# A change to a kernel

A Trainium2 kernel in raw Bass. Each change is traced through the code before it is run; then its result is given, and at the end why.

## The inputs

From the reference program:

~~~python
D_MODEL = 1024
BATCH = 1
SEQ = 256
DEPTH = 2
DEC_BATCH = 1
DEC_SEQ = 1024
PAST_LEN = 256
GRID_W = 64
N_EVEN = (DEPTH + 1) // 2
N_ODD = DEPTH // 2
A_WIDTH = D_MODEL // 2
A_GROUPS = 4
A_GROUP_DIM = A_WIDTH // A_GROUPS
CHUNK = 128
B_HEADS = 4
B_DK = (D_MODEL // 2) // B_HEADS
B_DV = (D_MODEL // 2) // B_HEADS
RET_CHUNK = 128
ROPE_BASE = 10000.0
ROPE_PAIRS_AXIS = B_DK // 4
POOL_WINDOWS = (2, 4, 8, 16)
POOL_GROUPS = len(POOL_WINDOWS)
POOL_DIM = D_MODEL // POOL_GROUPS
D_FF = 4 * D_MODEL
EPS = 1e-6
QK_W = B_HEADS * B_DK
V_W = B_HEADS * B_DV
IN_SPLITS = (A_WIDTH, 2 * A_WIDTH, 2 * A_WIDTH + QK_W, 2 * A_WIDTH + 2 * QK_W,
             2 * A_WIDTH + 2 * QK_W + V_W, 2 * A_WIDTH + 2 * QK_W + 2 * V_W)
IN_WIDTH = 2 * A_WIDTH + 2 * QK_W + 3 * V_W
OUT_WIDTH = A_WIDTH + V_W
kernel_name = "hybrid_gmlp_retention_pool_diffusion_step"
_drawn_inputs = setup_inputs
def setup_inputs(seed: int = 0) -> dict:
    key = jax.random.key(seed)
    ks = jax.random.split(key, 24)
    f32 = jnp.float32
    nrm = lambda k, shape, s: jax.random.normal(k, shape, f32) * s
    gammas = 1.0 - 2.0 ** (-5.0 - jnp.arange(B_HEADS, dtype=f32))
    decay_base = jnp.log(-jnp.log(gammas))
    return {
        "x_prompt": nrm(ks[0], (BATCH, SEQ, D_MODEL), 1.0),
        "x_sample": nrm(ks[1], (DEC_BATCH, DEC_SEQ, D_MODEL), 1.0),
        "state_ret": nrm(ks[2], (DEC_BATCH, N_EVEN, 2, B_HEADS, B_DK, B_DV), 0.5),
        "c": nrm(ks[3], (DEC_BATCH, D_MODEL), 1.0),
        "c_ctx": nrm(ks[4], (D_MODEL,), 1.0),
        "ada_w": nrm(ks[5], (DEPTH, D_MODEL, 6 * D_MODEL), 0.5 * D_MODEL ** -0.5),
        "ada_b": nrm(ks[6], (DEPTH, 6 * D_MODEL), 0.01),
        "norm_mix": 1.0 + nrm(ks[7], (DEPTH, D_MODEL), 0.05),
        "norm_mlp": 1.0 + nrm(ks[8], (DEPTH, D_MODEL), 0.05),
        "mlp_w1": nrm(ks[9], (DEPTH, D_MODEL, D_FF), D_MODEL ** -0.5),
        "mlp_w2": nrm(ks[10], (DEPTH, D_FF, D_MODEL), D_FF ** -0.5),
        "ev_w_in": nrm(ks[11], (N_EVEN, D_MODEL, IN_WIDTH), D_MODEL ** -0.5),
        "ev_w_s": nrm(ks[12], (N_EVEN, A_GROUPS, CHUNK, CHUNK), CHUNK ** -0.5),
        "ev_b_s": 1.0 + nrm(ks[13], (N_EVEN, A_GROUPS, CHUNK), 0.1),
        "ev_vnorm": 1.0 + nrm(ks[14], (N_EVEN, A_GROUPS, A_GROUP_DIM), 0.05),
        "ev_decay": decay_base[None, None, :] + nrm(ks[15], (N_EVEN, 2, B_HEADS), 0.1),
        "ev_w_out": nrm(ks[16], (N_EVEN, OUT_WIDTH, D_MODEL), OUT_WIDTH ** -0.5),
        "od_w_pool": nrm(ks[17], (N_ODD, POOL_GROUPS, POOL_DIM, POOL_DIM), POOL_DIM ** -0.5),
        "od_pool_scale": 1.0 + nrm(ks[18], (N_ODD, D_MODEL), 0.1),
        "final_norm": 1.0 + nrm(ks[19], (D_MODEL,), 0.05),
    }
def setup_inputs(seed=0):
    import zlib
    import numpy as np
    out = dict(_drawn_inputs(seed))
    spreads = {}
    factors = {'ev_b_s': 3.946,
     'ev_vnorm': 7.988,
     'state_ret': 2.749,
     'norm_mlp': 2.959,
     'od_pool_scale': 3.259}
    for name, (base, spread) in spreads.items():
        noise = np.random.default_rng([zlib.crc32(name.encode()), seed]).standard_normal(out[name].shape)
        drawn = base * np.exp(spread * noise) if base else spread * noise
        out[name] = __import__('jax').numpy.asarray(drawn.astype(out[name].dtype))
    for name, factor in factors.items():
        out[name] = (out[name] * factor).astype(out[name].dtype)
    return out
~~~

## The kernel

This version passes the check below. Parts that the changes do not touch are left out, as marked.

~~~python
import numpy as np
import concourse.bass as bass
from concourse import mybir
F32 = mybir.dt.float32
F32R = mybir.dt.float32r
ALU = mybir.AluOpType
ACT = mybir.ActivationFunctionType
P = 128
D = 1024
DT = D // P
SAMPLE, PROMPT = 1024, 256
T = SAMPLE + PROMPT
NT = T // P
NS = SAMPLE // P
HEADS = 4
HW = HEADS * P
F = 4096
UC = 256
NCH = F // UC
HT = UC // P
NMOD = 6 * DT
# ... lines 22 to 24 left out
PW = SAMPLE + PROMPT + 4 * PADW
TB = [(0, 512, 1), (512, 512, 1), (1024, 256, 0)]
# ... lines 27 to 34 stand in the diff
U_OUT = N_IN
N_OUT = D // UC
U_MLP = [U_OUT + N_OUT, U_OUT + N_OUT + 2 * NCH + 1]
# ... lines 38 to 45 stand in the diff
def add_numbers(order):
# ... lines 47 to 54 left out
ADDS = [add_numbers(o) for o in NORM_ORDER]
# ... lines 56 to 61 left out
def after(eng, sem, n):
    if isinstance(n, int) and n <= 0:
        return
    eng.wait_ge(sem, n)
def build(nc, ctx, x_prompt, x_sample, state_ret, c, c_ctx, ada_w, ada_b, norm_mix, norm_mlp, mlp_w1, mlp_w2,
          ev_w_in, ev_w_s, ev_b_s, ev_vnorm, ev_decay, ev_w_out, od_w_pool, od_pool_scale, final_norm,
          small_const, pos_const, rope_const, y_prompt, y_sample, new_state):
    KB = 1024
    base = (nc.sbuf_base + 31) // 32 * 32
    def at(name, kb, shape, dt=F32):
        return nc.alloc_sbuf_tensor_at(name, shape, dt, offset=base + int(kb * KB))
    A_H, A_L, A_X, A_M, A_E, A_R0, A_R1, A_ST, A_AD, A_C = 0, 40, 80, 120, 140, 160, 176, 192, 200, 204
    hH = at("hH", A_H, [P, DT, T], F32R)
    hL = at("hL", A_L, [P, DT, T], F32R)
    X = at("X", A_X, [P, DT, T])
    midH = at("midH", A_M, [P, HT, T], F32R)
    midL = at("midL", A_M + 10, [P, HT, T], F32R)
    ringH = [at(f"ringH{i}", a, [P, 2048], F32R) for i, a in enumerate((A_R0, A_R1))]
    ringL = [at(f"ringL{i}", a + 8, [P, 2048], F32R) for i, a in enumerate((A_R0, A_R1))]
    stage = at("stage", A_ST, [P, 2048])
# ... lines 82 to 86 left out
    ada0 = [at(f"ada0_{i}", a, [P, DT, UC]) for i, a in enumerate([A_L + 8 * j for j in range(5)]
                                                                   + [A_M, A_M + 8, A_R1])]
# ... lines 89 to 94 stand in the diff
    ga = [at(f"ga{i}", A_E + 4 + 2 * i, [P, 512]) for i in range(2)]
    gaH = [at(f"gaH{i}", A_E + 8 + 2 * i, [P, 512], F32R) for i in range(2)]
# ... lines 97 to 99 left out
    qk = at("qk", A_X, [P, 2 * HEADS, T])
    rope = at("rope", A_M, [P, 2, SAMPLE])
    swap = [at(f"swap{i}", A_M + 8 + 4 * i, [P, SAMPLE]) for i in range(2)]
# ... lines 103 to 111 left out
    off = [A_C]
    def small(name, shape):
        n = int(np.prod(shape[1:])) * 4
        t = at(name, off[0], shape)
        off[0] += ((n + 31) // 32 * 32) / KB
        return t
    csm = small("csm", [P, P + 2 + 64])
    ident = csm[:, 0:P]
# ... lines 120 to 122 left out
    sc2 = small("sc2", [P, DT, 2])
    mod = small("mod", [P, 2, NMOD, 2])
    gain = [small(f"gain{q}", [P, DT, 2]) for q in range(4)]
    gpool = small("gpool", [P, DT, 2])
    eps_t = small("eps_t", [P, 1])
    dec = small("dec", [P, 8])
# ... lines 129 to 153 stand in the diff
    g_dram = nc.dram_tensor("gate_spill", [4, P, NT, UC], F32, kind="Internal").ap()
# ... lines 155 to 162 left out
            x_prompt[0].rearrange("(n p) d -> p n d", p=P)]
# ... lines 164 to 175 stand in the diff
    in_mm, in_ev, ws_in, ws_mm, ws_ev = sem("in_mm"), sem("in_ev"), sem("ws_in"), sem("ws_mm"), sem("ws_ev")
    v_bn, v_stat, v_sd, v_rstd, v_norm = sem("v_bn"), sem("v_stat"), sem("v_sd"), sem("v_rstd"), sem("v_norm")
    sp_mm, t_ok, a_ok, a_hi, a_lo, a_spilled = (sem("sp_mm"), sem("t_ok"), sem("a_ok"), sem("a_hi"), sem("a_lo"),
                                                sem("a_spilled", 2))
    rope_in, swap_in, rot_s, rot_c, rot_ok, gate_out = (sem("rope_in"), sem("swap_in", 2), sem("rot_s"), sem("rot_c"),
                                                        sem("rot_ok"), sem("gate_out"))
    pos_in, tab_exp, tab_ok, state_in, zero_ok = sem("pos_in"), sem("tab_exp"), sem("tab_ok"), sem("state_in"), sem("zero_ok")
    s_out, s_back, a_pr, a_sum = sem("s_out", 2), sem("s_back", 2), sem("a_pr"), sem("a_sum")
    kt_mm, kx_ok, kv_mm, s_ok, new_out = sem("kt_mm"), sem("kx_ok"), sem("kv_mm"), sem("s_ok"), sem("new_out")
    sc_mm, pt_ok, qd_ok, y_mm, y_bn, y_stat = sem("sc_mm"), sem("pt_ok"), sem("qd_ok"), sem("y_mm"), sem("y_bn"), sem("y_stat")
# ... lines 186 to 196 left out
        t0, w, _ = TB[tb]
        return slice(t0, t0 + w)
    def pair_pass(out, w_hi_ap, w_lo_ap, m_hi_ap, m_lo_ap, first, last, weights_moving=False):
        if weights_moving:
            terms = ((m_hi_ap, w_hi_ap), (m_hi_ap, w_lo_ap), (m_lo_ap, w_hi_ap))
        else:
            terms = ((w_hi_ap, m_hi_ap), (w_hi_ap, m_lo_ap), (w_lo_ap, m_hi_ap))
        for n, (a, b) in enumerate(terms):
            mm = nc.tensor.matmul(out, a, b, start=first and n == 0, stop=last and n == 2)
        return mm
# ... lines 207 to 209 left out
        return (bank[6], bank[5], bank[4])[tb] if q in TURN else (bank[6], bank[0], bank[1])[tb]
# ... lines 211 to 214 left out
    def xn_done(tb, d):
        return ((xn_ok, xn_v)[d % 2], 4 * tb + d // 2 + 1)
    def xn_total(q):
# ... lines 218 to 224 stand in the diff
            return (out_mm, NTB * HT * (U - 2 - U_OUT + 1))
        if U == U_POOL:
# ... lines 227 to 232 left out
    def _(sp):
        def raw(U, view, split=DT):
            after(sp, w_lo, U)
            sp.dma_start(stage[:, :].rearrange("p (k n) -> p k n", k=split), view).then_inc(w_raw, 16)
        def raw_static(U):
            if U < U_OUT:
                raw(U, win_v[:, :, IN_UNITS[U][2]:IN_UNITS[U][2] + UC])
            elif U < U_MLP[0]:
                raw(U, wout_v[:, :, (U - U_OUT) * UC:(U - U_OUT + 1) * UC])
            elif U == U_POOL:
                raw(U, wpool_v)
            else:
                l = 1 if U > U_POOL else 0
                raw_mlp(l, (U - U_MLP[l]) // 2, (U - U_MLP[l]) % 2)
# ... lines 247 to 252 left out
        def ada_tile(n, l, col):
            after(sp, a_sum, n)
            sp.dma_start(ada_st[:, :, :], ada_v[l][:, :, bass.ds(col, P)]).then_inc(a_raw, 16)
        for tb in range(NTB):
            n0, n1 = TB[tb][0] // P, (TB[tb][0] + TB[tb][1]) // P
            sp.dma_start(xtok[:, n0:n1, :], x_in[tb]).then_inc(x_loaded[tb], 16)
        for i in range(8):
            sp.dma_start(ada0[i][:, :, :], ada_v[0][:, :, i * UC:(i + 1) * UC]).then_inc(ada0_in[i], 16)
        raw_static(0)
# ... lines 262 to 284 stand in the diff
                        sp.wait_ge(a_hi, i + 1)
# ... lines 286 to 288 left out
                if IN_UNITS[v][1] == 1:
                    sp.wait_ge(sp_mm, 2 * NTB * HT)
                    sp.dma_start(rope[:, :, :], rope_const).then_inc(rope_in, 16)
            if v == 8:
# ... lines 293 to 299 stand in the diff
                for d in range(2):
# ... lines 301 to 340 left out
        if 4 * 2 + 2 >= NT:
            sp.wait_ge(qd_ok, 16)
            sp.dma_start(X[:, :, cols(1)], x_dram[:, :, cols(1)]).then_inc(x_back, 16)
# ... lines 344 to 354 stand in the diff
            next1()
            ada_tile(n0 + 2, 1, col + 2 * P)
# ... lines 357 to 370 left out
    def _(act):
# ... lines 372 to 425 left out
        for i in range(GRP):
            square(0, i)
            if i == 2 * DT - 1:
# ... lines 429 to 436 stand in the diff
                if ui == 0 and g in (0, 4, 8):
                    apply_hi(0, g // 4)
                if ui == 10 and g == 1:
# ... lines 440 to 443 left out
                                                     scale=ned[:, 4 * (a % 2) + h:4 * (a % 2) + h + 1])
# ... lines 445 to 451 stand in the diff
                    elif kind == "val":
                        if half == 0 and g == 0:
# ... lines 454 to 461 left out
                else:
# ... lines 463 to 471 left out
                    else:
                        if kind == "q" and half == 0 and g == 0:
                            act.wait_ge(x_spilled, 16)
                        hd = (HEADS if kind == "k" else 0) + HT * half + f
                        ev = nc.scalar.activation(qk[:, hd, cols(tb)], src, ACT.Copy,
# ... lines 477 to 494 stand in the diff
                gates += 1
# ... lines 496 to 521 left out
        def mlp(l, ch, first=False, last=False):
# ... lines 523 to 591 left out
    def _(pool):
        def split_lo(U, slot=None):
            slot = U % 2 if slot is None else slot
            pool.wait_ge(w_hi, U + 1)
            nc.gpsimd.tensor_tensor(ringL[slot][:, :], stage[:, :], ringH[slot][:, :].bitcast(F32),
                                    ALU.subtract).then_inc(w_lo, 1)
        def add_square(q, i):
            t, d = NORM_ORDER[q][i]
            add = ADDS[q][(t, d)]
            if add is None:
                return
            pool.wait_ge(sq_ok, GRP * q + i + 1)
            after(pool, sum_add, ADDS_PER_NORM * q + add)
            nc.gpsimd.tensor_tensor(acc2[q % 2][:, cols(t)], acc2[q % 2][:, cols(t)], sq_b[add % 2][:, 0:TB[t][1]], ALU.add).then_inc(sum_add, 1)
# ... lines 606 to 612 left out
        def ada_product(n, pr):
            pool.wait_ge(a_raw, 16 * (n + 1))
            pool.wait_ge(silu_ok, 1)
            c0, c1 = (sc2[:, :, i].unsqueeze(2).to_broadcast([P, DT, P]) for i in range(2))
            nc.gpsimd.tensor_tensor(ada_pr[pr][:, :, :], ada_st[:, :, :], c0, ALU.mult).then_inc(a_pr, 1)
            nc.gpsimd.tensor_tensor(ada_st[:, :, :], ada_st[:, :, :], c1, ALU.mult).then_inc(a_pr, 1)
# ... lines 619 to 622 left out
        pool.wait_ge(xt_mm, GRP)
        for tb in range(NTB):
            pool.wait_ge(rstd_ok, tb + 1)
# ... lines 626 to 639 stand in the diff
                    pool.wait_ge(a_ok, i + 1)
                    after(pool, a_spilled[i % 2], 32 * (i // 2))
                    nc.gpsimd.tensor_copy(gaH[i % 2][:, 0:w], ga[i % 2][:, 0:w]).then_inc(a_hi, 1)
# ... lines 643 to 653 stand in the diff
                    nc.gpsimd.affine_select(out=tab[:, a, :, :], in_=tab[:, a, :, :], compare_op=ALU.is_ge, fill=0.0,
                                            base=0, pattern=[[0, HEADS], [sign, P]], channel_multiplier=-sign).then_inc(tab_ok, 1)
# ... lines 656 to 662 left out
        for k in range(NT + 2):
# ... lines 664 to 669 left out
            if n >= 0:
# ... lines 671 to 673 left out
                nc.gpsimd.tensor_tensor(y1, y1, gt[n % 2][:, 1, :, :].rearrange("p a n -> p (a n)"), ALU.mult).then_inc(gm_b, 1)
                pool.wait_ge(gm_b, n + 1)
# ... lines 676 to 684 stand in the diff
            if first:
                for tb in range(NTB):
                    apply_xn(2 * l + 1, tb)
            if first:
# ... lines 689 to 700 stand in the diff
        mlp(0, 0, first=True)
# ... lines 702 to 739 left out
    def _(dve):
        V = nc.vector
# ... lines 742 to 744 left out
        def gains(q, dst=None):
            l, m = q // 2, q % 2
            v0 = (32 if m else 16) + DT * l
# ... lines 748 to 755 stand in the diff
        def apply(q, tb):
# ... lines 757 to 759 left out
            for d in range(DT + 1):
# ... lines 761 to 771 left out
                if d > 0:
                    i = GRP * TURN[q] + DT * tb + d - 1
                    dve.wait_ge(h_hi, i + 1)
# ... lines 775 to 792 stand in the diff
        V.tensor_copy(vec[:, :], bank[5][:, 0:68]).then_inc(vec_ev, 1)
        dve.wait_ge(vec_mm, 2)
        V.tensor_copy(adab[:, :], bank[4][:, 0:2 * NMOD]).then_inc(vec_ev, 1)
        for i, (t, d) in enumerate(BY_BLOCK):
            dve.wait_ge(xt_mm, i + 1)
            V.tensor_copy(X[:, d, cols(t)], bank[i % 4][:, 0:TB[t][1]]).then_inc(xt_ev, 1)
        for tb in range(NTB):
            rstd(0, tb)
# ... lines 801 to 822 stand in the diff
                e = V.bn_stats(vst[:, 4 * n + g, :], vtok[:, n, g * P:(g + 1) * P])
# ... lines 824 to 831 left out
        for n in range(NT):
            for g in range(4):
                a, j = vtok[:, n, g * P:(g + 1) * P], 4 * n + g
                e = V.tensor_scalar(a, a, vmv[:, j, 0:1], vmv[:, j, 1:2], ALU.subtract, ALU.mult)
# ... lines 836 to 842 stand in the diff
                dve.wait_ge(sp_mm, i + 1)
                after(dve, a_lo, i - 1)
                chunks = dict(c=w // P)
                V.scalar_tensor_tensor(out=ga[i % 2][:, 0:w].rearrange("p (c i) -> p c i", **chunks),
                                       in0=bank[4 + i % 2][:, 0:w].rearrange("p (c i) -> p c i", **chunks),
                                       scalar=vec[:, 64 + g:65 + g],
# ... lines 849 to 869 stand in the diff
# ... lines 870 to 888 left out
        for k in range(NT + 3):
# ... lines 890 to 907 left out
            if 0 <= n < NT:
# ... lines 909 to 921 left out
                V.scalar_tensor_tensor(out=rnm[n % 2][:, :], in0=rmv[n % 2][:, :, 0], scalar=-1.0, in1=rmv[n % 2][:, :, 1],
                                       op0=ALU.mult, op1=ALU.mult).then_inc(y_nmr, 1)
        dve.wait_ge(x_back, 16 * NTB)
# ... lines 925 to 930 stand in the diff
                dve.wait_ge(mid_hi[l], n0 + g + 1)
# ... lines 932 to 938 left out
            for g in range(NTB * HT):
# ... lines 940 to 943 left out
                V.tensor_tensor(r, r, r, ALU.mult).then_inc(sqr_ok[l], 1)
                if g > 0:
# ... lines 946 to 955 stand in the diff
# ... lines 956 to 961 left out
# ... lines 962 to 969 stand in the diff
# ... lines 970 to 1005 left out
        for t, d in BY_BLOCK:
            V.scalar_tensor_tensor(out=yT[:, d, cols(t)], in0=X[:, d, cols(t)], scalar=vec[:, 48 + d:49 + d],
                                   in1=acc2[0][:, cols(t)], op0=ALU.mult, op1=ALU.mult).then_inc(yt_ok, 1)
        for n in range(NT):
            dve.wait_ge(yt_mm, 2 * n + 2)
# ... lines 1011 to 1024 stand in the diff
            pe.wait_ge(sum_add, ADDS_PER_NORM * q + need)
            nc.tensor.matmul(total_bank(q, tb)[:, 0:TB[tb][1]], ones[:, :], acc2[q % 2][:, cols(tb)], start=True, stop=True).then_inc(sum_mm, 1)
# ... lines 1027 to 1030 left out
        for tb in range(NTB):
            pe.wait_ge(x_loaded[tb], 16)
            n0 = TB[tb][0] // P
            for d in range(DT):
                i = DT * tb + d
                after(pe, xt_ev, i - 3)
# ... lines 1037 to 1051 stand in the diff
                n = RSTEPS[st][d]
# ... lines 1053 to 1058 left out
        def state_values(st):
            j = ADVANCE.index(st)
            for d in range(2):
# ... lines 1062 to 1066 left out
                for h in range(HEADS):
# ... lines 1068 to 1092 stand in the diff
                        ts = slice(g * P, (g + 1) * P)
# ... lines 1094 to 1101 left out
                if kind == "u":
# ... lines 1103 to 1110 left out
                    mm.then_inc(sp_mm, 1)
                if ui in R_UNITS and g % 2 == 1 and g // 2 < len(R_UNITS[ui]) and R_UNITS[ui][g // 2] in ADVANCE:
# ... lines 1113 to 1124 stand in the diff
                pe.wait_ge(ws_ev, 1)
        pe.wait_ge(in_ev, G)
# ... lines 1127 to 1154 left out
        G = 0
        for u in range(N_OUT):
# ... lines 1157 to 1159 left out
            for g in range(NTB * HT):
# ... lines 1161 to 1163 left out
                for k in order:
                    if G == 0 and k == 0:
                        pe.wait_ge(a_back, 32)
                    mm = pair_pass(bank[G % 4][:, 0:TB[tb][1]], wH[:, k, fs], wL[:, k, fs], hH[:, k, cols(tb)],
# ... lines 1168 to 1173 stand in the diff
            UA, n0 = U_MLP[l] + 2 * ch, NTB * HT * ch
# ... lines 1175 to 1186 left out
            for tb in range(1 if first else 0, NTB):
                if first:
                    pe.wait_ge(h_lo, GRP * (l + 1) + DT * (tb + 1))
                for f in range(HT):
                    g = HT * tb + f
                    after(pe, relu_ok[l], n0 + g - 1)
                    for k in range(DT):
# ... lines 1194 to 1204 stand in the diff
                for d in range(DT):
                    i = DT * tb + d
                    after(pe, m2_ev[l], GRP * ch + i - 3)
                    for k in range(HT):
# ... lines 1209 to 1217 stand in the diff
        with pe.Fori(1, NCH - 1) as ch:
# ... lines 1219 to 1221 left out
        wH, wL = (r[U_POOL % 2][:, :].rearrange("p (k n) -> p k n", k=DT) for r in (ringH, ringL))
        for i, (tb, d) in enumerate(BY_PAIR):
# ... lines 1224 to 1231 left out
        for tb in range(NTB):
# ... lines 1233 to 1251 left out
    small = np.ones((P, P + 2 + 64), np.float32)
# ... lines 1253 to 1268 left out
    rope = np.stack([np.concatenate([cos, cos]), np.concatenate([-sin, sin])], axis=1).astype(np.float32)
# ... lines 1270 to 1286 left out
~~~

## The check

Each version is built for the chip and then run in the instruction-level simulator with its race detector on. The run must end, and the outputs must be finite and agree with the reference within bounds. A version can fail by a data race, a semaphore race, a deadlock, NaN or inf, wrong values, a read of memory that it has not written, or a refusal by the build. The simulator fills memory that was never written with NaN and refuses most reads of bytes that still belong to an earlier tile.

## Change 1, to the kernel above

~~~diff
--- before.py
+++ after.py
@@ -27,8 +27,9 @@
 NTB = len(TB)
 GRP = NTB * DT
 GRID_W = 64
-IN_UNITS = ([("v", i, 512 + i * UC, True) for i in range(2)] + [("u", i, i * UC, False) for i in range(2)]
-            + [("q", i, 1024 + i * UC, False) for i in range(2)] + [("k", i, 1536 + i * UC, False) for i in range(2)]
+IN_UNITS = ([("v", i, 512 + i * UC, True) for i in range(2)] + [("q", 0, 1024, False)]
+            + [("u", i, i * UC, False) for i in range(2)] + [("q", 1, 1024 + UC, False)]
+            + [("k", i, 1536 + i * UC, False) for i in range(2)]
             + [("val", i, 2048 + i * UC, True) for i in range(2)] + [("gf", i, 2560 + i * UC, True) for i in range(2)]
             + [("gb", i, 3072 + i * UC, True) for i in range(2)])
 N_IN = len(IN_UNITS)
@@ -38,8 +39,13 @@
 U_POOL = U_MLP[1] - 1
 IN_GROUPS = [NT if tok else NTB * HT for _, _, _, tok in IN_UNITS]
 IN_CUM = [sum(IN_GROUPS[:i]) for i in range(N_IN + 1)]
-ADA_IN = NMOD - 2 * DT
-ADA_PER_CHUNK = NMOD // NCH
+ADA_BATCH = NMOD // NCH
+ADA_IN_UNITS = {0: 0, 3: 1, 4: 2, 5: 3, 6: 4, 7: 5, 8: 6, 9: 7}
+ADA_IN = ADA_BATCH * len(ADA_IN_UNITS)
+ADA_L0 = NMOD - 2 * DT
+ADA_OUT_TILES = [range(n, min(n + ADA_BATCH, ADA_L0)) for n in range(ADA_IN, ADA_L0, ADA_BATCH)]
+BATCHES_IN = len(ADA_IN_UNITS)
+BATCHES_L0 = BATCHES_IN + len(ADA_OUT_TILES)
 BY_BLOCK = [(t, d) for t in range(NTB) for d in range(DT)]
 BY_PAIR = [(t, HT * u + f) for u in range(DT // HT) for t in range(NTB) for f in range(HT)]
 NORM_ORDER = [BY_BLOCK, BY_PAIR, BY_BLOCK, BY_PAIR, BY_BLOCK]
@@ -89,6 +95,7 @@
     xnT = at("xnT", A_H, [P, DT, T])
     rows = at("rows", A_R1 + 8, [P, P])
     ada_rows = at("ada_rows", A_R1 + 8.5, [P, P])
+    mod_rows = at("mod_rows", A_E, [2, 2 * DT * P])
     vtok = at("vtok", A_M, [P, NT, 512])
     ug = [at(f"ug{i}", A_E + 2 * i, [P, 512]) for i in range(2)]
     ws_raw = at("ws_raw", A_E, [P, 4, P])
@@ -129,25 +136,29 @@
     ned = small("ned", [P, 8])
     kd = small("kd", [P, 8])
     cd = small("cd", [P, 8])
-    ada_sum = [small(f"ada_sum{i}", [P, 2, P]) for i in range(2)]
     vmv = small("vmv", [P, NT * 4, 2])
     vst = small("vst", [P, NT * 4, 6])
     rst = [small(f"rst{i}", [P, 8, 6]) for i in range(2)]
     rmv = [small(f"rmv{i}", [P, 8, 2]) for i in range(2)]
     rnm = [small(f"rnm{i}", [P, 8]) for i in range(2)]
     ones = small("ones", [P, P])
+    ones_r = at("ones_r", off[0], [P, 8], F32R)
+    off[0] += 32 / KB
     A_V = off[0]
     r_b = [at(f"relu{i}", A_V + 2 * i, [P, 512]) for i in range(3)]
     acc2 = [at("acc0", A_E + 15, [P, T]), at("acc1", A_V + 6, [P, T])]
     ada_pr = [at("ada_pr_in", A_V, [P, DT, P]), at("ada_pr_mlp", A_E, [P, DT, P])]
-    ada_sum_in = [at(f"ada_sum_in{i}", A_V + 8 + i, [P, 2, P]) for i in range(3)]
+    ada_sum = [at("ada_sum_in", A_V + 4, [P, ADA_BATCH, 2, P]), at("ada_sum_mlp", A_E + 8, [P, ADA_BATCH, 2, P])]
+    ada_sH = [at("ada_sh_in", A_V + 7, [P, ADA_BATCH, 2, P], F32R), at("ada_sh_mlp", A_E + 4, [P, ADA_BATCH, 2, P], F32R)]
+    ada_sL = [at("ada_sl_in", A_V + 10, [P, ADA_BATCH, 2, P], F32R), at("ada_sl_mlp", A_E + 8, [P, ADA_BATCH, 2, P], F32R)]
     kx = [at(f"kx{i}", A_V + 4 * i, [P, 2, HEADS, P]) for i in range(2)]
     gt = [at(f"gt{i}", A_V + 4 * i, [P, 2, 2, UC]) for i in range(2)]
     S = [[at("SF0", A_AD, [P, HEADS, P]), at("SF1", A_AD + 2, [P, HEADS, P])],
          [at("SB0", A_M + 18, [P, HEADS, P]), at("SB1", A_V + 8, [P, HEADS, P])]]
-    assert base + (A_V + 11) * KB <= nc.sbuf_usable_end, (base + (A_V + 11) * KB, nc.sbuf_usable_end)
+    assert base + (A_V + 13) * KB <= nc.sbuf_usable_end, (base + (A_V + 13) * KB, nc.sbuf_usable_end)
     bank = [nc.alloc_psum_tensor(f"bank{i}", [P, 512], F32) for i in range(8)]
     ADA_BANK, WS_BANK = bank[7], bank[6]
+    ADA_COL0 = 4 * DT
     x_dram = nc.dram_tensor("x_spill", [P, DT, T], F32, kind="Internal").ap()
     a_dram = nc.dram_tensor("a_spill", [2, P, HEADS, T], F32, kind="Internal").ap()
     s_dram = nc.dram_tensor("state_spill", [2, NT, P, HEADS * P], F32, kind="Internal").ap()
@@ -164,12 +175,12 @@
     y_out = [y_sample[0, n * P:(n + 1) * P, :] for n in range(NS)] + [y_prompt[0, n * P:(n + 1) * P, :] for n in range(2)]
     def sem(name, n=None):
         return nc.alloc_semaphore(name) if n is None else [nc.alloc_semaphore(f"{name}{i}") for i in range(n)]
-    const_in, x_loaded, ada0_in = sem("const_in"), sem("x_loaded", NTB), sem("ada0_in", 8)
+    const_in, ones_ok, x_loaded, ada0_in = sem("const_in"), sem("ones_ok"), sem("x_loaded", NTB), sem("ada0_in", 8)
     fill_ok, vec_mm, vec_ev, silu_ok = sem("fill_ok"), sem("vec_mm"), sem("vec_ev"), sem("silu_ok")
     dec_exp, dec_neg, dec_tab = sem("dec_exp"), sem("dec_neg"), sem("dec_tab")
     xt_mm, xt_ev, x_spilled, ada0_mm, mod_ok, gain_ok = (sem("xt_mm"), sem("xt_ev"), sem("x_spilled"), sem("ada0_mm"),
                                                          sem("mod_ok"), sem("gain_ok"))
-    xn_v, h_lo_p = sem("xn_v"), sem("h_lo_p")
+    xn_v, row_ok, row_mm, a_shi, a_slo = sem("xn_v"), sem("row_ok"), sem("row_mm"), sem("a_shi"), sem("a_slo")
     w_raw, w_hi, w_lo, a_raw, a_mm = sem("w_raw"), sem("w_hi"), sem("w_lo"), sem("a_raw"), sem("a_mm")
     sq_ok, sum_add, sum_mm, rms_ok, rstd_ok = sem("sq_ok"), sem("sum_add"), sem("sum_mm"), sem("rms_ok"), sem("rstd_ok")
     xn_ok, hs_ok, h_hi, h_lo = sem("xn_ok"), sem("hs_ok"), sem("h_hi"), sem("h_lo")
@@ -218,7 +229,7 @@
         return 0 if q == 0 else GRP // 2 + GRP * (TURN[q] - 1)
     def slot_free(U):
         if U < 2:
-            return (ada0_mm, 2 * DT)
+            return (ada0_mm, 8)
         if U <= U_OUT + 1:
             return (in_mm, IN_CUM[U - 1])
         if U <= U_MLP[0] + 1:
@@ -262,23 +273,27 @@
         raw_static(1)
         sp.wait_ge(xt_ev, GRP)
         sp.dma_start(x_dram, X[:, :, :]).then_inc(x_spilled, 16)
-        n_ada = 0
+        def ada_l0(n):
+            ada_tile(n, 0, (2 * DT + n) * P)
         for v in range(N_IN):
-            tiles = min(3, ADA_IN - n_ada)
-            weights_after = tiles if v == 0 else min(tiles, 1)
-            for j in range(tiles + 1):
-                if j == weights_after and v + 2 <= U_OUT:
-                    raw_static(v + 2)
-                if j < tiles:
-                    ada_tile(n_ada, 0, (2 * DT + n_ada) * P)
-                    n_ada += 1
+            is_u = IN_UNITS[v][0] == "u"
+            n_ada = ADA_BATCH * ADA_IN_UNITS.get(v, 0)
+            if v in ADA_IN_UNITS:
+                ada_l0(n_ada)
+            if v + 2 <= U_OUT:
+                raw_static(v + 2)
+            if v in ADA_IN_UNITS and not is_u:
+                ada_l0(n_ada + 1)
+                ada_l0(n_ada + 2)
             if v == 0:
                 sp.wait_ge(h_lo, GRP)
                 sp.dma_start(ws_raw[:, :, :], ev_w_s[0].rearrange("g i j -> i g j")).then_inc(ws_in, 16)
                 sp.dma_start(bias_b[:, :, :].rearrange("p g i -> p (g i)"),
                              ev_b_s.rearrange("o g i -> o (g i)").to_broadcast([P, 4 * P])).then_inc(ws_in, 16)
-            if IN_UNITS[v][0] == "u":
+            if is_u:
                 for tb in range(NTB):
+                    if tb > 0:
+                        ada_l0(n_ada + tb)
                     for f in range(HT):
                         i = (IN_UNITS[v][1] * NTB + tb) * HT + f
                         g, w = HT * IN_UNITS[v][1] + f, TB[tb][1]
@@ -293,7 +308,7 @@
                 sp.wait_ge(rot_ok, 2 * HEADS)
                 sp.dma_start(tab[:, :, :, :].rearrange("p a h i -> p (a h i)"), pos_const).then_inc(pos_in, 16)
             if v == 10:
-                sp.wait_ge(a_mm, ADA_IN)
+                sp.wait_ge(a_sum, ADA_IN)
                 for d in range(2):
                     sp.dma_start(S[d][0][:, :, :], state_ret[0, 0, d].rearrange("h d e -> d h e")).then_inc(state_in, 16)
             for st in R_UNITS.get(v, ()):
@@ -344,11 +359,17 @@
         sp.wait_ge(sc_mm, NT)
         sp.wait_ge(qd_ok, 2 * NT)
         sp.dma_start(X[:, :, cols(2)], x_dram[:, :, cols(2)]).then_inc(x_back, 16)
-        for U in range(U_OUT + 2, U_MLP[0] + 2):
-            raw_static(U)
+        sp.wait_ge(y_mm, 2 * NT)
+        for u in range(N_OUT):
+            tiles = ADA_OUT_TILES[u] if u < len(ADA_OUT_TILES) else []
+            for n in tiles[:1]:
+                ada_l0(n)
+            raw_static(U_OUT + 2 + u)
+            for n in tiles[1:]:
+                ada_l0(n)
         def mlp0_loads(ch, next0, next1):
-            n0 = ADA_IN + ADA_PER_CHUNK * ch
-            col = ADA_PER_CHUNK * P * ch
+            n0 = ADA_L0 + ADA_BATCH * ch
+            col = ADA_BATCH * P * ch
             ada_tile(n0, 1, col)
             next0()
             ada_tile(n0 + 1, 1, col + P)
@@ -429,8 +450,17 @@
                 rms(0, 0)
         rms(0, 1)
         rms(0, 2)
-        act.wait_ge(w_raw, 16)
-        nc.scalar.activation(ringH[0][:, :], stage[:, :], ACT.Copy).then_inc(w_hi, 1)
+        for b in range(4):
+            act.wait_ge(ada0_mm, 2 * (b + 1))
+            nc.scalar.activation(mod_rows[0:2, 512 * b:512 * (b + 1)], bank[b][0:2, :], ACT.Copy).then_inc(row_ok, 1)
+            if b == 1:
+                act.wait_ge(w_raw, 16)
+                nc.scalar.activation(ringH[0][:, :], stage[:, :], ACT.Copy).then_inc(w_hi, 1)
+        def swap_halves(hd):
+            after(act, rot_ok, hd - 1)
+            act.wait_ge(in_ev, IN_CUM[IN_UNITS.index(("qk"[hd // HEADS], hd % HEADS // HT, 1024 + P * (hd - hd % HT), False))] + HT + hd % HT + 1)
+            for a, b in ((0, P // 2), (P // 2, 0)):
+                act.dma_start(swap[hd % 2][a:a + P // 2, :], qk[b:b + P // 2, hd, 0:SAMPLE]).then_inc(swap_in[hd % 2], 16)
         G, gates = 0, 0
         for ui, (kind, half, _, tok) in enumerate(IN_UNITS):
             for g in range(IN_GROUPS[ui]):
@@ -445,7 +475,7 @@
                     e.then_inc(tab_exp, 1)
                 act.wait_ge(in_mm, G + 1)
                 if tok:
-                    src = bank[G % 4][:, 0:UC]
+                    src = bank[G if ui == 0 and g < 8 else G % 4][:, 0:UC]
                     lo, hi = half * UC, (half + 1) * UC
                     if kind == "v":
                         ev = nc.scalar.activation(vtok[:, g, lo:hi], src, ACT.Gelu_apprx_tanh)
@@ -477,18 +507,17 @@
                                                   scale=float(P) ** -0.5 if kind == "k" else 1.0)
                 ev.then_inc(in_ev, 1)
                 G += 1
-                if kind in "qk" and tb == 1:
-                    if hd == 0:
-                        act.wait_ge(sp_mm, 2 * NTB * HT)
-                    after(act, rot_ok, hd - 1)
-                    act.wait_ge(in_ev, G)
-                    for a, b in ((0, P // 2), (P // 2, 0)):
-                        act.dma_start(swap[hd % 2][a:a + P // 2, :], qk[b:b + P // 2, hd, 0:SAMPLE]).then_inc(swap_in[hd % 2], 16)
+                if kind in "qk" and tb == 1 and hd >= HT:
+                    swap_halves(hd)
+                if ui == 2 and g == 3:
+                    act.wait_ge(v_stat, NT)
+                    nc.scalar.activation(vmv[:, :, 1], vmv[:, :, 1], ACT.Sqrt, bias=eps_t[:, :]).then_inc(v_sd, 1)
                 if g == 0:
                     split_static(ui + 1)
-            if kind == "v" and half == 1:
-                act.wait_ge(v_stat, NT)
-                nc.scalar.activation(vmv[:, :, 1], vmv[:, :, 1], ACT.Sqrt, bias=eps_t[:, :]).then_inc(v_sd, 1)
+            if kind == "u" and half == 1:
+                act.wait_ge(sp_mm, 2 * NTB * HT)
+                swap_halves(0)
+                swap_halves(1)
             if kind in ("gf", "gb"):
                 act.wait_ge(in_ev, G)
                 act.dma_start(g_dram[gates], gate_st[:, :, :]).then_inc(gate_out, 16)
@@ -626,14 +655,16 @@
             for d in range(0, DT, 2):
                 nc.gpsimd.tensor_tensor(xnT[:, d, cols(tb)], X[:, d, cols(tb)], acc2[0][:, cols(tb)], ALU.mult).then_inc(xn_ok, 1)
         split_lo(0)
-        n_ada = 0
+        def rotate_cos(hd):
+            pool.wait_ge(rope_in, 16)
+            pool.wait_ge(swap_in[hd % 2], 32 * (hd // 2 + 1))
+            nc.gpsimd.tensor_tensor(qk[:, hd, 0:SAMPLE], qk[:, hd, 0:SAMPLE], rope[:, 0, :], ALU.mult).then_inc(rot_c, 1)
         for ui, (kind, half, _, tok) in enumerate(IN_UNITS):
-            split_lo(ui + 1) if ui > 0 else None
-            for _ in range(min(3, ADA_IN - n_ada)):
-                ada_product(n_ada, 0)
-                n_ada += 1
-            if ui == 0:
-                split_lo(1)
+            split_lo(ui + 1)
+            n_ada = ADA_BATCH * ADA_IN_UNITS.get(ui, 0)
+            if ui in ADA_IN_UNITS and kind != "u":
+                for j in range(ADA_BATCH):
+                    ada_product(n_ada + j, 0)
             if kind == "u":
                 for g in range(NTB * HT):
                     i, w = NTB * HT * half + g, TB[g // HT][1]
@@ -643,11 +674,12 @@
                     pool.wait_ge(a_hi, i + 1)
                     nc.gpsimd.tensor_tensor(gaL[i % 2][:, 0:w], ga[i % 2][:, 0:w], gaH[i % 2][:, 0:w].bitcast(F32),
                                             ALU.subtract).then_inc(a_lo, 1)
-            if kind in "qk":
-                for hd in ((HEADS if kind == "k" else 0) + HT * half + f for f in range(HT)):
-                    pool.wait_ge(rope_in, 16)
-                    pool.wait_ge(swap_in[hd % 2], 32 * (hd // 2 + 1))
-                    nc.gpsimd.tensor_tensor(qk[:, hd, 0:SAMPLE], qk[:, hd, 0:SAMPLE], rope[:, 0, :], ALU.mult).then_inc(rot_c, 1)
+                    if g % 2 == 1:
+                        ada_product(n_ada + g // 2, 0)
+            if kind in "qk" and ui > 2 or kind == "u" and half == 1:
+                h0 = 0 if kind == "u" else (HEADS if kind == "k" else 0) + HT * half
+                rotate_cos(h0)
+                rotate_cos(h0 + 1)
             if ui == 10:
                 pool.wait_ge(tab_exp, 1)
                 for a, sign in ((0, 1), (1, -1)):
@@ -676,9 +708,13 @@
                 pool.wait_ge(gm_f, n + 1)
                 nc.gpsimd.tensor_tensor(y0, y0, y1, ALU.add).then_inc(b_ok, 1)
         split_lo(U_OUT + 1)
+        pool.wait_ge(y_mm, 2 * NT)
         for u in range(N_OUT):
-            for i in range(NTB * HT * u, NTB * HT * (u + 1)):
-                add_square(1, i)
+            tiles = ADA_OUT_TILES[u] if u < len(ADA_OUT_TILES) else []
+            for i in range(NTB * HT):
+                add_square(1, NTB * HT * u + i)
+                if i % 2 == 1 and i // 2 < len(tiles):
+                    ada_product(tiles[i // 2], 1)
             if u < N_OUT - 1:
                 split_lo(U_OUT + 2 + u)
         def mlp(l, ch, first=False, last=False):
@@ -689,12 +725,12 @@
                 pool.wait_ge(h_lo, GRP * (l + 2))
             split_lo(U_MLP[l] + 2 * ch + 1, (U_MLP[l] + 1) % 2)
             if l == 0:
-                ada_product(ADA_IN + ADA_PER_CHUNK * ch, 1)
+                ada_product(ADA_L0 + ADA_BATCH * ch, 1)
             if not (l == 1 and last):
                 split_lo(U_MLP[l] + 2 * ch + 2, U_MLP[l] % 2)
             if l == 0:
-                ada_product(ADA_IN + ADA_PER_CHUNK * ch + 1, 1)
-                ada_product(ADA_IN + ADA_PER_CHUNK * ch + 2, 1)
+                ada_product(ADA_L0 + ADA_BATCH * ch + 1, 1)
+                ada_product(ADA_L0 + ADA_BATCH * ch + 2, 1)
             if last:
                 for i in range(GRP):
                     add_square(2 * l + 2, i)
@@ -748,8 +784,9 @@
             V.scalar_tensor_tensor(out=gain[q][:, :, :], in0=mod[:, l, 3 * DT * m + DT:3 * DT * m + 2 * DT, :], scalar=1.0,
                                    in1=vec[:, v0:v0 + DT].unsqueeze(2).to_broadcast([P, DT, 2]),
                                    op0=ALU.add, op1=ALU.mult).then_inc(gain_ok, 1)
-        def mods(l, j0, j1, col, nth):
-            V.tensor_tensor(mod[:, l, j0:j1, :], ADA_BANK[:, col:col + 2 * (j1 - j0)].rearrange("p (j c) -> p j c", c=2),
+        def mods(l, j0, j1, col, nth, copies=2):
+            V.tensor_tensor(mod[:, l, j0:j1, :],
+                            ADA_BANK[:, col:col + 2 * copies * (j1 - j0)].rearrange("p (j c r) -> p j c r", c=2, r=copies)[:, :, :, 0],
                             adab[:, NMOD * l + j0:NMOD * l + j1].unsqueeze(2).to_broadcast([P, j1 - j0, 2]),
                             ALU.add).then_inc(mod_ok, 1)
             dve.wait_ge(mod_ok, nth)
@@ -775,18 +812,31 @@
                     dve.wait_ge(hs_ok, i + 1)
                     V.tensor_tensor(hL[:, d - 1, cols(tb)], hs_b[i % 2][:, 0:w], hH[:, d - 1, cols(tb)].bitcast(F32),
                                     ALU.subtract).then_inc(h_lo, 1)
-        def ada_reduce(n, pr, dst, ring):
-            after(dve, a_mm, n + 1 - ring)
+        def ada_reduce(n, j, pr, batch):
+            if pr == 1 and j == 0:
+                after(dve, a_mm, batch)
+            elif j == 0:
+                after(dve, a_slo, batch)
             for i, src in enumerate((ada_pr[pr], ada_st)):
                 dve.wait_ge(a_pr, 2 * n + i + 1)
-                e = V.tensor_reduce(dst[:, i, :], src[:, :, :].rearrange("p k n -> p n k"), mybir.AxisListType.X, ALU.add)
+                e = V.tensor_reduce(ada_sum[pr][:, j, i, :], src[:, :, :].rearrange("p k n -> p n k"), mybir.AxisListType.X,
+                                    ALU.add)
             e.then_inc(a_sum, 1)
+        def ada_halves(n, pr, batch):
+            dve.wait_ge(a_sum, n + 1)
+            after(dve, a_mm, batch)
+            V.tensor_copy(ada_sH[pr][:, :, :, :], ada_sum[pr][:, :, :, :]).then_inc(a_shi, 1)
+            dve.wait_ge(a_shi, batch + 1)
+            V.tensor_tensor(ada_sL[pr][:, :, :, :], ada_sum[pr][:, :, :, :], ada_sH[pr][:, :, :, :].bitcast(F32),
+                            ALU.subtract).then_inc(a_slo, 1)
         def update(mm, n, ev, src, gate_ap, t, d, own):
             dve.wait_ge(mm, n)
             if own is not None:
                 after(dve, *own)
             V.scalar_tensor_tensor(out=X[:, d, cols(t)], in0=src[:, 0:TB[t][1]], scalar=gate_ap, in1=X[:, d, cols(t)],
                                    op0=ALU.mult, op1=ALU.add).then_inc(ev, 1)
+        dve.wait_ge(fill_ok, 2)
+        V.tensor_copy(ones_r[:, :], ones[:, 0:8]).then_inc(ones_ok, 1)
         dve.wait_ge(dec_exp, 1)
         V.tensor_scalar(ned[:, :], dec[:, :], -1.0, None, ALU.mult).then_inc(dec_neg, 1)
         dve.wait_ge(vec_mm, 1)
@@ -801,22 +851,20 @@
             dve.wait_ge(rstd_ok, tb + 1)
             for d in range(1, DT, 2):
                 V.tensor_tensor(xnT[:, d, cols(tb)], X[:, d, cols(tb)], acc2[0][:, cols(tb)], ALU.mult).then_inc(xn_v, 1)
-        dve.wait_ge(ada0_mm, 2 * DT)
+        dve.wait_ge(row_mm, 1)
         dve.wait_ge(vec_ev, 2)
-        mods(0, 0, 2 * DT, 0, 1)
+        mods(0, 0, 2 * DT, 0, 1, 1)
         gains(0)
         dve.wait_ge(gain_ok, 1)
         for tb in range(NTB):
             apply(0, tb)
-        n_ada = [0]
-        def ada_reduces():
-            for _ in range(min(3, ADA_IN - n_ada[0])):
-                ada_reduce(n_ada[0], 0, ada_sum_in[n_ada[0] % 3], 3)
-                n_ada[0] += 1
-        ada_reduces()
+        def ada_batch(b):
+            for j in range(ADA_BATCH):
+                ada_reduce(ADA_BATCH * b + j, j, 0, b)
+            ada_halves(ADA_BATCH * b + ADA_BATCH - 1, 0, b)
+        ada_batch(0)
         dve.wait_ge(ws_mm, 1)
         V.tensor_copy(wsT[:, :, :].rearrange("p g i -> p (g i)"), WS_BANK[:, :]).then_inc(ws_ev, 1)
-        ada_reduces()
         for n in range(NT):
             dve.wait_ge(in_ev, IN_CUM[1] + n + 1)
             for g in range(4):
@@ -836,7 +884,8 @@
             e.then_inc(v_norm, 1)
         dve.wait_ge(ws_in, 32)
         for half in range(HT):
-            ada_reduces()
+            ui = 3 + half
+            b = ADA_IN_UNITS[ui]
             for g6 in range(NTB * HT):
                 i, tb = NTB * HT * half + g6, g6 // HT
                 g, w = HT * half + g6 % HT, TB[tb][1]
@@ -849,21 +898,23 @@
                                        in1=bias_b[:, g, :].unsqueeze(1).to_broadcast([P, w // P, P]),
                                        op0=ALU.mult, op1=ALU.add).then_inc(t_ok, 1)
                 dve.wait_ge(t_ok, i + 1)
-                dve.wait_ge(in_ev, IN_CUM[2 + half] + g6 + 1)
+                dve.wait_ge(in_ev, IN_CUM[ui] + g6 + 1)
                 V.tensor_tensor(ga[i % 2][:, 0:w], ga[i % 2][:, 0:w], ug[i % 2][:, 0:w], ALU.mult).then_inc(a_ok, 1)
+                if g6 % 2 == 1:
+                    ada_reduce(ADA_BATCH * b + g6 // 2, g6 // 2, 0, b)
+            ada_halves(ADA_BATCH * b + ADA_BATCH - 1, 0, b)
         dve.wait_ge(rope_in, 16)
         for hd in range(2 * HEADS):
-            if hd % 2 == 0:
-                ada_reduces()
             dve.wait_ge(swap_in[hd % 2], 32 * (hd // 2 + 1))
             V.tensor_tensor(swap[hd % 2][:, :], swap[hd % 2][:, :], rope[:, 1, :], ALU.mult).then_inc(rot_s, 1)
             dve.wait_ge(rot_s, hd + 1)
             dve.wait_ge(rot_c, hd + 1)
             V.tensor_tensor(qk[:, hd, 0:SAMPLE], qk[:, hd, 0:SAMPLE], swap[hd % 2][:, :], ALU.add).then_inc(rot_ok, 1)
-        while n_ada[0] < ADA_IN:
-            ada_reduces()
-        dve.wait_ge(a_mm, ADA_IN)
-        mods(0, 2 * DT, NMOD, 4 * DT, 2)
+            if hd % 2 == 1:
+                ada_batch(3 + hd // 2)
+        ada_batch(BATCHES_IN - 1)
+        dve.wait_ge(a_mm, BATCHES_IN)
+        mods(0, 2 * DT, 5 * DT, ADA_COL0, 2)
         gains(1)
         dve.wait_ge(dec_tab, 3)
         dve.wait_ge(state_in, 32)
@@ -925,6 +976,13 @@
         dve.wait_ge(mod_ok, 2)
         for i, (t, d) in enumerate(BY_PAIR):
             update(out_mm, i + 1, out_ev, bank[i % 4], mod[:, 0, 2 * DT + d, TB[t][2]:TB[t][2] + 1], t, d, None)
+            u, j = i // (NTB * HT), i % (NTB * HT) // 2
+            if i % 2 == 1 and u < len(ADA_OUT_TILES) and j < len(ADA_OUT_TILES[u]):
+                ada_reduce(ADA_OUT_TILES[u][j], j, 1, BATCHES_IN + u)
+                if j == len(ADA_OUT_TILES[u]) - 1:
+                    ada_halves(ADA_OUT_TILES[u][j], 1, BATCHES_IN + u)
+        dve.wait_ge(a_mm, BATCHES_L0)
+        mods(0, 5 * DT, NMOD, ADA_COL0 + 4 * 3 * DT, 3)
         def mlp(l, ch, first=False, last=False):
             n0 = NTB * HT * ch
             def hidden_lo(g):
@@ -946,10 +1004,12 @@
                     hidden_lo(g - 1)
             hidden_lo(NTB * HT - 1)
             if l == 0:
-                ada_reduce(ADA_IN + ADA_PER_CHUNK * ch, 1, ada_sum[0], 2)
+                ada_reduce(ADA_L0 + ADA_BATCH * ch, 0, 1, BATCHES_L0 + ch)
             for i, (t, d) in enumerate(BY_BLOCK):
                 if l == 0 and i in (DT, 2 * DT):
-                    ada_reduce(ADA_IN + ADA_PER_CHUNK * ch + i // DT, 1, ada_sum[i // DT % 2], 2)
+                    ada_reduce(ADA_L0 + ADA_BATCH * ch + i // DT, i // DT, 1, BATCHES_L0 + ch)
+                    if i == 2 * DT:
+                        ada_halves(ADA_L0 + ADA_BATCH * ch + ADA_BATCH - 1, 1, BATCHES_L0 + ch)
                 n = GRP * ch + i
                 update(m2_mm[l], n + 1, m2_ev[l], bank[2 + i % 4], mod[:, l, 5 * DT + d, TB[t][2]:TB[t][2] + 1], t, d,
                        (m2_ev[l], n + 1 - GRP))
@@ -962,8 +1022,8 @@
         with dve.Fori(1, NCH - 1) as ch:
             mlp(0, ch)
         mlp(0, NCH - 1, last=True)
-        dve.wait_ge(a_mm, ADA_IN + NMOD)
-        mods(1, 0, NMOD, 0, 3)
+        dve.wait_ge(a_mm, BATCHES_L0 + NCH)
+        mods(1, 0, NMOD, 0, 4)
         gains(2)
         V.tensor_tensor(gpool[:, :, :], mod[:, 1, 2 * DT:3 * DT, :], vec[:, 56:56 + DT].unsqueeze(2).to_broadcast([P, DT, 2]),
                         ALU.mult).then_inc(gain_ok, 1)
@@ -1011,14 +1071,13 @@
             V.tensor_copy(ytok[:, n, 512:1024], bank[(2 * n + 1) % 4][:, :]).then_inc(yt_evv, 1)
     @block.tensor
     def _(pe):
-        def ada_mult(wt, out_ap, count):
-            for k in range(DT):
-                mm = nc.tensor.matmul(out_ap, wt(k), sc2[:, k, :], start=(k == 0), stop=(k == DT - 1))
-            mm.then_inc(count, 1)
-        def ada_total(n, src, col):
-            pe.wait_ge(a_sum, n + 1)
-            for i in range(2):
-                mm = nc.tensor.matmul(ADA_BANK[:, col(i)], src[:, i, :], ones[:, 0:1], start=True, stop=True)
+        def ada_total(batch, tiles, pr, col):
+            pe.wait_ge(a_slo, batch + 1)
+            for j in range(tiles):
+                for i in range(2):
+                    out = ADA_BANK[:, col(4 * j + 2 * i)]
+                    nc.tensor.matmul(out, ada_sH[pr][:, j, i, :], ones_r[:, 0:2], start=True, stop=False)
+                    mm = nc.tensor.matmul(out, ada_sL[pr][:, j, i, :], ones_r[:, 0:2], start=False, stop=True)
             mm.then_inc(a_mm, 1)
         def total(q, tb):
             need = 1 + max(a for (t, d), a in ADDS[q].items() if t == tb and a is not None)
@@ -1037,15 +1096,20 @@
                 for n in range(TB[tb][1] // P):
                     mm = nc.tensor.transpose(bank[i % 4][:, n * P:(n + 1) * P], xtok[:, n0 + n, d * P:(d + 1) * P], ident)
                 mm.then_inc(xt_mm, 1)
-            if tb > 0:
-                total(0, tb - 1)
-        total(0, NTB - 1)
         pe.wait_ge(silu_ok, 1)
+        pe.wait_ge(xt_ev, GRP)
         for i in range(8):
             pe.wait_ge(ada0_in[i], 16)
-            for f in range(HT):
-                j = HT * i + f
-                ada_mult(lambda k: ada0[i][:, k, f * P:(f + 1) * P], ADA_BANK[:, 2 * j:2 * j + 2], ada0_mm)
+            for k in range(DT):
+                mm = nc.tensor.matmul(bank[i // 2][0:2, UC * (i % 2):UC * (i % 2 + 1)], sc2[:, k, :], ada0[i][:, k, :],
+                                      start=(k == 0), stop=(k == DT - 1))
+            mm.then_inc(ada0_mm, 1)
+            if i in (0, 3, 5):
+                total(0, (0, 3, 5).index(i))
+        for j in range(2 * DT):
+            after(pe, row_ok, j // 4 + 1)
+            mm = nc.tensor.transpose(ADA_BANK[:, 2 * j:2 * j + 2], mod_rows[0:2, j * P:(j + 1) * P], ident[0:2, 0:2])
+        mm.then_inc(row_mm, 1)
         def state_keys(st):
             j = ADVANCE.index(st)
             for d in range(2):
@@ -1068,25 +1132,26 @@
                     mm = nc.tensor.matmul(bank[6 + d][:, h * P:(h + 1) * P], kx[j % 2][:, d, h, :],
                                           val[:, n, h * P:(h + 1) * P], start=True, stop=True)
                 mm.then_inc(kv_mm, 1)
-        G, n_ada = 0, 0
+        G = 0
         pe.wait_ge(mod_ok, 1)
         for ui, (kind, half, _, tok) in enumerate(IN_UNITS):
             pe.wait_ge(w_lo, ui + 1)
             wH, wL = (r[ui % 2][:, :].rearrange("p (k n) -> p k n", k=DT) for r in (ringH, ringL))
             if ui == 0:
-                for k in range(DT):
-                    pe.wait_ge(h_lo, k + 1)
-                    for g in range(4):
-                        ts = slice(g * P, (g + 1) * P)
-                        mm = pair_pass(bank[g][:, 0:UC], wH[:, k, :], wL[:, k, :], hH[:, k, ts], hL[:, k, ts],
-                                       k == 0, k == DT - 1, weights_moving=True)
-                        if k == DT - 1:
-                            mm.then_inc(in_mm, 1)
-                G = 4
-            for g in range(4 if ui == 0 else 0, IN_GROUPS[ui]):
+                for tb in range(NTB):
+                    for k in range(DT):
+                        pe.wait_ge(h_lo, DT * tb + k + 1)
+                        for g in range(TB[tb][0] // P, (TB[tb][0] + TB[tb][1]) // P):
+                            if k == 0:
+                                after(pe, in_ev, g - 7)
+                            ts = slice(g * P, (g + 1) * P)
+                            mm = pair_pass(bank[g % 8][:, 0:UC], wH[:, k, :], wL[:, k, :], hH[:, k, ts], hL[:, k, ts],
+                                           k == 0, k == DT - 1, weights_moving=True)
+                            if k == DT - 1:
+                                mm.then_inc(in_mm, 1)
+                G = IN_GROUPS[0]
+            for g in range(0 if ui > 0 else G, IN_GROUPS[ui]):
                 tb = (0 if g < 4 else 1 if g < 8 else 2) if tok else g // HT
-                if ui == 0:
-                    pe.wait_ge(h_lo, DT * (tb + 1))
                 after(pe, in_ev, G - 3)
                 for k in range(DT):
                     if tok:
@@ -1113,12 +1178,13 @@
                     state_keys(R_UNITS[ui][g // 2])
                 if ui in R_UNITS and g % 2 == 0 and g > 0 and g // 2 - 1 < len(R_UNITS[ui]) and R_UNITS[ui][g // 2 - 1] in ADVANCE:
                     state_values(R_UNITS[ui][g // 2 - 1])
-            for _ in range(min(3, ADA_IN - n_ada)):
-                c0 = 4 * DT + 2 * n_ada
-                ada_total(n_ada, ada_sum_in[n_ada % 3], lambda i: slice(c0 + i, c0 + i + 1))
-                n_ada += 1
+            if ui - 1 in ADA_IN_UNITS:
+                b = ADA_IN_UNITS[ui - 1]
+                c0 = ADA_COL0 + 4 * ADA_BATCH * b
+                ada_total(b, ADA_BATCH, 0, lambda i: slice(c0 + i, c0 + i + 2))
             if ui == 0:
                 pe.wait_ge(ws_in, 32)
+                pe.wait_ge(in_ev, 8)
                 for g in range(4):
                     mm = nc.tensor.transpose(WS_BANK[:, g * P:(g + 1) * P], ws_raw[:, g, :], ident)
                 mm.then_inc(ws_mm, 1)
@@ -1168,6 +1234,9 @@
                                    hL[:, k, cols(tb)], k == order[0], k == order[-1])
                 mm.then_inc(out_mm, 1)
                 G += 1
+            if 0 < u <= len(ADA_OUT_TILES):
+                c1 = ADA_COL0 + 4 * ADA_OUT_TILES[u - 1][0]
+                ada_total(BATCHES_IN + u - 1, len(ADA_OUT_TILES[u - 1]), 1, lambda i: slice(c1 + i, c1 + i + 2))
         for tb in range(NTB):
             total(1, tb)
         def mlp(l, ch, first=False, last=False):
@@ -1194,11 +1263,6 @@
                         mm = pair_pass(bank[g % 2][:, 0:TB[tb][1]], aH[:, k, f * P:(f + 1) * P], aL[:, k, f * P:(f + 1) * P],
                                        hH[:, k, cols(tb)], hL[:, k, cols(tb)], k == 0, k == DT - 1)
                     mm.then_inc(m1_mm[l], 1)
-            def ada(j):
-                if l == 0:
-                    c0 = 2 * ADA_PER_CHUNK * ch + 2 * j
-                    ada_total(ADA_IN + ADA_PER_CHUNK * ch + j, ada_sum[j % 2],
-                              lambda i: slice(c0 + i, c0 + i + 1) if isinstance(ch, int) else bass.ds(c0 + i, 1))
             pe.wait_ge(w_lo, UA + 2)
             for tb in range(NTB):
                 pe.wait_ge(mid_lo[l], n0 + HT * (tb + 1))
@@ -1209,9 +1273,12 @@
                         mm = pair_pass(bank[2 + i % 4][:, 0:TB[tb][1]], bH[:, k, d * P:(d + 1) * P], bL[:, k, d * P:(d + 1) * P],
                                        midH[:, k, cols(tb)], midL[:, k, cols(tb)], k == 0, k == HT - 1)
                     mm.then_inc(m2_mm[l], 1)
-                ada(tb)
                 if last and tb > 0:
                     total(2 * l + 2, tb - 1)
+            if l == 0:
+                c2 = 4 * ADA_BATCH * ch
+                ada_total(BATCHES_L0 + ch, ADA_BATCH, 1,
+                          lambda i: slice(c2 + i, c2 + i + 2) if isinstance(ch, int) else bass.ds(c2 + i, 2))
             if last:
                 total(2 * l + 2, NTB - 1)
         mlp(0, 0, first=True)
~~~

### Trace

1. The hunks in order.
 - `IN_UNITS`: new order v0, v1, q0, u0, u1, q1, k0, k1, val, gf, gb.
 - ADA constants: batches of three tiles, `ADA_IN`=24, `ADA_L0`=32, `BATCHES_IN`=8, `BATCHES_L0`=11.
 - Buffers: `mod_rows`, `ones_r`, `ada_sum`, `ada_sH`, `ada_sL`; `ADA_COL0`=32.
 - Semaphores: `ones_ok`, `row_ok`, `row_mm`, `a_shi`, `a_slo`; `slot_free` counts eight `ada0_mm`.
 - SP: ada loads per unit, in the u loops and in the out phase; `a_sum` wait at v=10.
 - ACT: `mod_rows` copies, `swap_halves`, eight-bank evacuation, moved Sqrt.
 - Pool: products and cosine rotations moved.
 - DVE: reductions split into high and low halves; `mods` with copies.
 - PE: transposed first ada product, `ada_total` per batch, unit 0 over eight banks.

2. Start-up. Does the row product meet live PSUM? `bank[i // 2][0:2, ...]` uses banks 0 to 3 after `pe.wait_ge(xt_ev, GRP)`. For i=0 and 1 the two groups share bank 0 one after the other, so a second start clears only bits of a finished group. Output is [2,256], 1 KiB. Both operands are fp32 SBUF. The interleaved totals take banks 6, 5, 4, since `TURN[q]` is indexed for q=0 in `apply`. ACT runs rms for all three blocks first, and total(0,2) is issued at i=5, so the i=7 product depends on no copy. Closed.

3. Do the transposes read written rows? Copy b writes 512 columns, four tiles; j=0 waits `row_ok` 1, j=15 waits 4. A [2,128] input with a 2×2 identity gives [128,2] at columns 2j, 2j+1. `mods(..., 1, 1)` reads columns 0 to 31 with r=1, so c selects the same `sc2` column as before. `ws_raw` reuses `A_E` after `h_lo` GRP, which is downstream of `row_mm`.

4. Unit 0. g=0..7 take banks 0..7; g=8 and 9 take 0 and 1 after `in_ev` 1 and 2. ACT reads `bank[G if ui == 0 and g < 8 else G % 4]`, giving 0..7, 0, 1. Unit 1 begins at G=10, bank 2, after `in_ev` 7, and continues to bank 3 after 8. Bank 7 is `ADA_BANK`: DVE read it before `mod_ok` 1, which PE awaits. The next write there is batch 0 after unit 1, whose waits exceed `in_ev` 8. Bank 6 is guarded by `pe.wait_ge(in_ev, 8)`. The Trainium skill makes two engines in one bank and quadrant an error; these waits separate them.

5. Arithmetic of a batch. `ada_sum` holds [3,2,128] floats, 3 KiB. High is the F32R copy, low is sum minus high. Tile j, column i goes to 4j+2i, two equal columns from `ones_r[:, 0:2]`. Layer 0 tile n uses 32+4n: n=0..23 gives 32..127, n=24..31 gives 128..159. `mods(0, 16, 40, 32, 2)` reads 96 columns; the third call reads 128..159. Layer 1 fills 0..191 at 12ch; its first write needs an `a_slo` that DVE produces after the third `mods`. Shapes agree. `ones_r` is written near the head of DVE's queue; PE reads it only after `a_slo`, a later increment of the same strict FIFO queue.

6. Buffer reuse. Can the next reduction overwrite a sum still in use? For pr=0, `after(dve, a_slo, batch)` releases the sum, and `ada_halves` waits `a_mm` ≥ batch before sH and sL. For pr=1, sL shares bytes with the sum at `A_E+8`; the subtraction is elementwise over equal addresses, and the next reduction waits `a_mm`. `ada_pr` and `ada_st` are refilled only after SP sees `a_sum` n. Closed.

7. Units 3 and 4. SP loads tile 3 after `a_sum` 3, then raw(5) after `w_lo` 5, which Pool's `split_lo(4)` supplies first in ui=3 from ACT's g=0 split. Then SP waits for a_hi 1 and 2, and loads tile 4 once DVE's reduction after g6=1 makes `a_sum` 4. Pool multiplies after g=1, 3, 5, DVE reduces after the same indices: no inversion. Rope then waits `sp_mm` 12, so `vtok` is free; `swap_halves(0)` waits for the same count.

8. Rotations. `swap_halves(2)` looks up ("q",1,1280), which exists; (5) gives ("k",0,1536); (7) gives ("k",1,1792). The wait adds HT+f+1, the block-1 group. Could batches block? Batch 4 follows hd=3, its products come in Pool ui=6, after cosines 2 and 3 in ui=5; its halves wait `a_mm` 4, issued after unit 6. ACT in unit 7 waits `rot_ok` 5, after batch 4; nothing there needs unit 7 complete. Batch 5 needs `a_mm` 5, after unit 7; batch 7 needs 7, after unit 9; batch 7's total follows unit 10. SP at v=10 now waits `a_sum` 24, the last read of `ada_st` before SF0 lands there. No cycle.

9. Early q. `qk` overwrites `X` at unit 2. `act.wait_ge(x_spilled, 16)` still guards it, and normalized rows were made before `h_lo`. The Sqrt at unit 2, g=3 waits `v_stat` from earlier `in_ev`. Closed.

10. Out phase, the tightest handshake. At i=7 DVE has incremented `out_ev` to 8, then waits `a_mm` 9. That total follows all of u=1, G=6..11. Bank reuse `G % 4` needs G=7 evacuated before G=11: `out_ev` 8, exactly available. At i=13 the wait is `a_mm` 10 and G=17 needs 14, also available. The guard line itself is left out; the count above is what four banks require. Pool multiplies after `add_square` of i=1, 3, 5, each following its update, so DVE's reductions are fed. SP's raw(17) follows `a_sum` 27, made at i=5. Closed.

11. `ada_st` over SF0/SF1 and `A_E` tenants. SP and Pool wait `y_mm` 20 before loading; whether an outgoing state DMA is still reading SF is in left-out lines. The out-phase tenants of `A_E`, such as the square buffers, are also left out.

12. MLP. `ada_reduce` j=0 waits `a_mm` 11+ch, the previous chunk's total; halves come at i=16, before PE's total after m2. Final wait is 27.

13. Space. Two 1 KiB sums leave and 32 bytes enter, so `A_V` drops 2016 bytes while the extent rises 2048: net +32 bytes. The limit and some smalls are not printed; nothing shows it crossed.

14. Forecast: the riskiest new access is the batch wait inside the out phase, closed by four-bank slack reaching exactly `out_ev` 8 and 14. No fault follows from the printed lines; the remaining doubt is the hidden placements and the 32 bytes. A pass is expected.

Verdict before the run: it passes the check (chance of passing: 79 in 100).

### Result

The version read memory that it had not written, or went out of bounds.

~~~text
RuntimeError: Attempt to read data for sbuf tensor ada_sum_mlp_145 (id: 102) accessed memory that's potentially conflicting with
  - ada_sl_mlp_149 (line 78, 
~~~

## Trying a fix

The message, cut after `line 78,`, reports a read of `ada_sum_mlp` that meets bytes of `ada_sl_mlp`. Both tensors start at `A_E + 8` and hold three tiles of 1 KiB per partition. `ADA_OUT_TILES` is 24 to 26, 27 to 29, and 30 to 31. Batches 8 and 9 reduce three tiles each, and their subtraction puts low halves over all three sums. Batch 10 reduces only tiles 0 and 1. `ada_halves`, added by the change, still reads `ada_sum[pr][:, :, :, :]`, so its third tile is batch 9's low half. PE already limits `ada_total` to `len(ADA_OUT_TILES[u - 1])`. The repair must limit both operations of `ada_halves` to the tiles just reduced. Moving the low half would need 3 KiB elsewhere and would still convert a stale sum. Every other printed call follows three reductions.

~~~diff
--- before.py
+++ after.py
@@ -823,10 +823,10 @@
                                     ALU.add)
             e.then_inc(a_sum, 1)
-        def ada_halves(n, pr, batch):
+        def ada_halves(n, pr, batch, tiles=ADA_BATCH):
             dve.wait_ge(a_sum, n + 1)
             after(dve, a_mm, batch)
-            V.tensor_copy(ada_sH[pr][:, :, :, :], ada_sum[pr][:, :, :, :]).then_inc(a_shi, 1)
+            V.tensor_copy(ada_sH[pr][:, 0:tiles, :, :], ada_sum[pr][:, 0:tiles, :, :]).then_inc(a_shi, 1)
             dve.wait_ge(a_shi, batch + 1)
-            V.tensor_tensor(ada_sL[pr][:, :, :, :], ada_sum[pr][:, :, :, :], ada_sH[pr][:, :, :, :].bitcast(F32),
+            V.tensor_tensor(ada_sL[pr][:, 0:tiles, :, :], ada_sum[pr][:, 0:tiles, :, :], ada_sH[pr][:, 0:tiles, :, :].bitcast(F32),
                             ALU.subtract).then_inc(a_slo, 1)
         def update(mm, n, ev, src, gate_ap, t, d, own):
@@ -981,5 +981,5 @@
                 ada_reduce(ADA_OUT_TILES[u][j], j, 1, BATCHES_IN + u)
                 if j == len(ADA_OUT_TILES[u]) - 1:
-                    ada_halves(ADA_OUT_TILES[u][j], 1, BATCHES_IN + u)
+                    ada_halves(ADA_OUT_TILES[u][j], 1, BATCHES_IN + u, j + 1)
         dve.wait_ge(a_mm, BATCHES_L0)
         mods(0, 5 * DT, NMOD, ADA_COL0 + 4 * 3 * DT, 3)
~~~

Batch 10 now reads only the two sums its reductions wrote, and PE reads the same two pairs of halves. Semaphore counts and the space total stay as they were, and three-tile batches keep their full range. One risk is that the subtraction, whose output lies over its own input under another tensor name, is itself refused. Another is a fault later in the MLP or in hidden placements. The two-tile arithmetic fits the message closely, so a pass is likelier than not. Chance of passing: 80 in 100.

The patched version passed the check.

The pass confirms that batch 10 has to read no more than the two tiles it reduced. It also shows that the in-place subtract under two names is accepted, the risk that the forecast named. The patch cures the stale read and gives up neither an overlap nor a part of the change. The copy's and the subtract's slices were not tested apart, and the patched version was not run on a chip.

## Why change 1 failed

The rule that decides the case is the check's own: most reads of bytes that belong to another tile are refused. The access pattern of a read under this check may cover no more of a shared buffer than was written under that name since the other tile took it. Before the change each `ada_sum` was a tile of its own, filled whole by each reduction and read by PE, with no batch that could fall short.

On a chip (not run) the outputs would be unharmed: PE takes two tiles of batch 10, and the next batch rewrites all three slots.

The trace in hindsight. Step 6 closed the shared bytes with "the subtraction is elementwise over equal addresses, and the next reduction waits `a_mm`", taking it that each batch rewrites the whole of `ada_sum[1]` before the halves read it. Order was tested; the extent of the write was not. The patched version keeps the shared bytes and the elementwise subtract, so those were not the fault.

Step 5 fixed a batch at [3,2,128], and step 10 ran the out phase at i=7 and i=13 for waits only. Going on to i=15 gives u=2, j=1, where `j == len(ADA_OUT_TILES[u]) - 1` already holds and `ada_halves` runs with two slots rewritten. The `min(n + ADA_BATCH, ADA_L0)` in the constants and the unsliced `ada_sum[pr][:, :, :, :]` show it.

The bank, column and space counts in steps 4, 5, 10 and 13 hold on recount. The claim in step 14 that no fault follows from the printed lines is wrong.

To carry over. When a change batches work into a buffer whose bytes another tile also uses, run the last, short batch and compare the slots it writes with the slots the next instruction reads under that name.
